# A change to a kernel

A Trainium2 kernel in raw Bass. Each change is traced through the code before it is run; then its result is given, and at the end why.

## The inputs

From the reference program:

~~~python
D_MODEL = 1024
BATCH = 1
SEQ = 512
DEPTH = 1
N_META = 16
BLOCK = 128
META_PAD = BLOCK - N_META
HEAD_DIM = 64
SB_HEADS = (D_MODEL // 2) // HEAD_DIM
RWKV_HEADS = (D_MODEL // 2) // HEAD_DIM
SB_WIDTH = SB_HEADS * HEAD_DIM
RWKV_WIDTH = RWKV_HEADS * HEAD_DIM
MIX_WIDTH = SB_WIDTH + RWKV_WIDTH
D_FF = 2816
W_LORA = 32
A_LORA = 32
G_LORA = 96
N_RWKV_COLS = 3 * RWKV_WIDTH + W_LORA + A_LORA + G_LORA
IN_COLS = 3 * SB_WIDTH + N_RWKV_COLS
RMS_EPS = 1e-6
LNX_EPS = 64e-5
GRID_W = 64
A_HEADS = 4
B_HEADS = 8
NA_ROWS_MAX = 8
NA_COLS = 16
C_HEADS = 8
C_KV_HEADS = 2
WINDOW = 128
T5_BUCKETS = 32
T5_MAX_DIST = 128
N_BRANCH = 3
BRANCH_W = 512
A_COLS = 3 * A_HEADS * 2 * HEAD_DIM
B_COLS = 3 * B_HEADS * HEAD_DIM
C_COLS = (C_HEADS + 2 * C_KV_HEADS) * HEAD_DIM
IN_COLS_2 = A_COLS + B_COLS + C_COLS
EPS = 1e-6
NEG = -1e30
_drawn_inputs = setup_inputs
def setup_inputs(seed=0):
    out = dict(first_inputs(seed))
    for name, value in second_inputs(seed + 1).items():
        if name != "x":
            out[name + "_2"] = value
    return out
def setup_inputs(seed=0):
    import zlib
    import numpy as np
    out = dict(_drawn_inputs(seed))
    spreads = {}
    factors = {'ffn1_norm': 4.651,
     'mix_norm': 2.909,
     'rwkv_w_up': 3.522,
     'rwkv_k_k': 20.167,
     'rwkv_k_a': 2.77,
     'rwkv_lnx_w': 21.291,
     'rwkv_lnx_b': 21.362,
     'ffn2_norm': 6.824,
     'lambda_q2_2': 4.614,
     'lambda_k2_2': 175.288,
     'subln_gain_2': 2.885,
     'sink_logits_2': 66.333,
     'norm_ffn2_2': 3.049}
    for name, (base, spread) in spreads.items():
        noise = np.random.default_rng([zlib.crc32(name.encode()), seed]).standard_normal(out[name].shape)
        drawn = base * np.exp(spread * noise) if base else spread * noise
        out[name] = __import__('jax').numpy.asarray(drawn.astype(out[name].dtype))
    for name, factor in factors.items():
        out[name] = (out[name] * factor).astype(out[name].dtype)
    return out
~~~

## The kernel

This version passes the check below. Parts that the changes do not touch are left out, as marked.

~~~python
import itertools
import math
from contextlib import ExitStack
import numpy as np
import concourse.bass as bass
from concourse import mybir
F32 = mybir.dt.float32
F32R = mybir.dt.float32r
ALU = mybir.AluOpType
ACT = mybir.ActivationFunctionType
AX = mybir.AxisListType
D = 1024
DT = D // 128
NM, SEQ = 16, 512
L = NM + SEQ
HALF = L // 2
DFF = 2816
FT = DFF // 128
HD = 64
EPS = 1e-6
# ... lines 21 to 23 left out
CH = 64
# ... lines 25 to 27 left out
FULL, REAL = "all tokens", "real tokens"
# ... lines 29 to 31 left out
FRONT = CH - NM
LP = FRONT + L
VECS = {}
def _vec_columns():
    at = 0
# ... lines 37 to 41 left out
        VECS[name] = at
        at += n
    return at
NVEC = _vec_columns()
# ... lines 46 to 49 left out
CHUNK = {name: C_CHUNK + 64 * i for i, name in enumerate(
# ... lines 51 to 119 left out
SEMAPHORES = (
    ["load", "cst", "eps", "small", "gate_up", "rows", "stored"]
    + [f"x{k}" for k in range(DT)] + [f"w_in{i}" for i in range(NR)]
    + ["w_hi", "w_lo", "w_used",
# ... lines 124 to 128 left out
       "ends", "chi", "rho", "bonus", "guard", "rec", "kk", "kappa", "kap", "beta",
       "cleared", "scored", "nb", "xc", "fscored", "turned", "bcv", "t1", "tu", "xv", "vh",
       "lt", "half", "pm", "corner", "ks", "rs", "solved", "sa", "updated", "outs", "grown", "state", "yb",
       "y_hi", "y_lo",        "rowc", "lam",
              "hank0", "hank1", "rpb0", "rpb1", "rpb2", "bias",
       "v_moved", "v_turn", "a_min", "a_sink", "a_sq", "f_scl"])
GOES_ON = {"m1": ("lora", 8), "m2": ("knorm", 4), "gated": ("rkb", 4), "a_z": ("sb_z", 24),
           "a_turn": ("sb_turn", 32), "a_val": ("sb_val", 4), "brow": ("xv", 9), "mean": ("sig", 4), "csq": ("asig", 4),
           "sdev": ("ksq", 4), "a_exp": ("sb_keep", 24), "a_sexp": ("tanh", 2), "a_pt": ("sb_pt", 32),
           "vr_root": ("dinv", 4), "g_sig": ("bcv", 18), "m_hi": ("vh", 9),
           "yh": ("kroot", 4), "cen": ("kn", 4), "srec": ("lw", 4), "nt1": ("ran", 4), "nt2": ("am", 4),
           "fin": ("kp", 4), "a_sum": ("sb_scan", 8), "vr_sum": ("sb_diff", 8),
# ... lines 141 to 146 stand in the diff
        self.engine, self.sems, self.passed = engine, sems, {}
    def wait_ge(self, name, value):
        if value > self.passed.get(name, 0):
            self.passed[name] = value
            self.engine.wait_ge(self.sems[name], value + GOES_ON.get(name, ("", 0))[1])
def taken_in_turn(takes, slots):
    at = {}
# ... lines 154 to 160 stand in the diff
ROWS_OF_GRID = "all tokens, halves of whole rows"
DOWN = list(range(0, DFF, SLOT))
def mixer_units():
    units = [("a", h, i) for h in range(4) for i in range(4)]
    for p in range(4):
        units += [("b", p, g) for g in range(4)]
        if p == 0:
            units.append(("root", 0, 0))
        elif p < 3:
# ... lines 170 to 239 left out
def build(nc, dram, out):
    ctx = ExitStack()
    with ctx:
        S = {name: ctx.enter_context(nc.semaphore("s_" + name)) for name in SEMAPHORES}
        S.update({name: S[old] for name, (old, _) in GOES_ON.items()})
        base = -(-nc.sbuf_base // 32) * 32
        total_cols = (nc.sbuf_usable_end - base) // 4
        names = set()
        def place(name, at, *shape, dtype=F32):
            n = -(-int(np.prod(shape)) // 8) * 8
            assert at % 8 == 0 and at + n <= total_cols, (name, at, n, total_cols)
            while name in names:
                name += "_"
            names.add(name)
            t = nc.alloc_sbuf_tensor_at(name, [128, *shape], dtype, offset=base + 4 * at)
            return t[tuple(slice(None) for _ in range(len(shape) + 1))], at + n
        X, at = place("X", 0, DT, L)
        WR, at = place("WR", at, NR, SLOT)
        WH, at = place("WH", at, NSPLIT, SLOT, dtype=F32R)
        WL, at = place("WL", at, NSPLIT, SLOT, dtype=F32R)
        CST, at = place("CST", at, NCONST)
        VEC, at = place("VEC", at, NVEC)
        RT, at = place("RT", at, L)
        TMP, at = place("TMP", at, 4, L)
        SM, at = place("SM", at, 64)
        ENDS, at = place("ENDS", at, 4, 1 + SEQ // CH)
        EPSV = SM[:, 62:64]
        RCOL = SM[:, 56:61]
        AT_N = at
# ... lines 269 to 277 stand in the diff
        QK, at = place("QK", KEEP, 8, L)
        V, at = place("V", at, 5, 512)
        AT_RKV = at
        GAP = AT_RKV - KEEP
        CHANNELS, at = place("CHANNELS", KEEP, GAP + 12 * LP)
        RKV = CHANNELS[:, GAP:].rearrange("p (a n) -> p a n", a=12)
        WA, at = place("WA", at, L)
        XG, AFTER_XG = place("XG", at, L)
        RAW, _ = place("RAW", AFTER_XG, 2, L + 1)
        LORA, _ = place("LORA", AFTER_XG + 4 * L, 2, 512)
        KEEPS, at = place("KEEPS", AT_N, 4, 1344)
        PROD, at = place("PROD", at, 1344)
        RENEW, at = place("RENEW", at, 1344)
        assert at <= FREE
        AFTER, _ = place("AFTER", AFTER_XG, 1792)
        TURNED = [TMP.rearrange("p a n -> p (a n)")[:, 0:1792], AFTER]
        KAPPA, BETA = (CHANNELS[:, 4 * LP * i:4 * LP * (i + 1)].rearrange("p (a n) -> p a n", a=4) for i in range(2))
        LORA_G, at = place("LORA_G", KEEP + 8 * LP, 512)
        ST, at = place("ST", at, 2, 4, HD)
# ... lines 297 to 299 left out
        DEC, at = place("DEC", AT_N, 4, L)
        T, at = place("T", at, 2, 6, L)
# ... lines 302 to 322 left out
        at = chunk_home(0, AT_N, None)
        at = chunk_home(1, at, None)
        at = chunk_home(2, at, 0)
        assert at <= FREE
        at = chunk_home(3, AFTER_BONUS, 768)
        assert at <= (total_cols - L) // 8 * 8
        RS, SA = (flat_tmp[:, 1536 + 256 * i:1792 + 256 * i].rearrange("p (a n) -> p a n", a=4) for i in range(2))
        STT, _ = place("STT", KEEP + 8 * LP + 1024, 4, HD)
        CEN, at = place("CEN", AFTER_BONUS, 2, L)
        SQ2, at = place("SQ2", at, 2, L)
        MEAN, at = place("MEAN", at, 2, L)
        YHI, _ = place("YHI", KEEP, DT, L, dtype=F32R)
        YLO, _ = place("YLO", AT_RKV, DT, L, dtype=F32R)
        QK2, at = place("QK2", FREE, 22, L)
        VA, at = place("VA", at, 5, 512)
        VB, at = place("VB", at, 5, 512)
        VC, AFTER_V = place("VC", at, 5, 128)
        ROWS, at = place("ROWS", AFTER_V, 2, NREL)
        HOT, at = place("HOT", at, NREL)
        TAB, at = place("TAB", at, 12)
        WIN, at = place("WIN", at, NREL)
        YL, at = place("YL", AFTER_V, 12, SEQ, dtype=F32R)
        VT, _ = place("VT", AFTER_V + 8 * SEQ - 64, 4, L)
        OA, _ = place("OA", AFTER_V + 8 * SEQ, 16, 128)
        VMB, at = place("VMB", at, 6, 128)
        STAT, at = place("STAT", at, 6, 5, 2)
        NSINK, at = place("NSINK", at, NH)
        NORMS, at = place("NORMS", at, 4, 16)
        SQUARED, at = place("SQUARED", at, 128)
        assert at <= total_cols
        flat = TMP.rearrange("p a n -> p (a n)")
        VBO = flat[:, 0:1536].rearrange("p (a n) -> p a n", a=3)
        YH, at = place("YH", FREE, 12, SEQ, dtype=F32R)
        MH, at = place("MH", at, DT, SEQ, dtype=F32R)
        ML, at = place("ML", at, DT, SEQ, dtype=F32R)
        assert at <= AFTER_V
        P, at = place("P", AT_N, 6, L)
        PT, at = place("PT", at, 2, 896)
        HANK, at = place("HANK", at, 2, 912)
        BIAS, at = place("BIAS", at, 3, 544)
        assert at <= FREE
        SINK = SM[:, 8:16]
        def cst(name, rows=128, cols=128):
            return CST[0:rows, CONSTS[name]:CONSTS[name] + cols]
        def vec(name, i=0, lo=0, hi=128):
            return VEC[lo:hi, VECS[name] + i:VECS[name] + i + 1]
        def pcols(pair, R, lo=0, hi=128):
# ... lines 370 to 376 left out
        def spans(pair, R):
            if R is FULL:
                return [(PS[:, 2 * pair + a, 0:HALF], a * HALF, (a + 1) * HALF) for a in range(2)]
            if R is ROWS_OF_GRID:
                return [(PS[:, 2 * pair, 0:272], 0, 272), (PS[:, 2 * pair + 1, NM:272], 272, L)]
            return [(PS[:, 2 * pair, 0:SEQ], NM, L)]
        plan = weight_plan(dram)
        U = unit_places(dram)
        scale = HD ** -0.5
        def ffn_takes(f):
            s = FFN[f][5]
            takes = []
            for m in range(FT):
# ... lines 390 to 395 stand in the diff
            first = [(("head", sem, 0), (sem, 1)), (("root", root), ("rt", ROOTS[root]))]
            return first + [(("head", sem, i), (sem, i + 1)) for i in range(1, 8)]
        def qk2_made(i):
# ... lines 399 to 401 left out
        pair_of = taken_in_turn(
            ffn_takes(0) + heads_takes(1, "qk") + value_takes("in_v", 5, "v_out")
            + [(("shift", i), ("sh_raw", i + 1)) for i in range(14)], 4)
        takes = []
        for g in range(2):
            for c in (2 * g, 2 * g + 1):
                takes += [(("lora", c, 0), ("sig", c + 1)), (("lora", c, 1), ("asig", c + 1))]
            takes += [(("ss", c), ("kroot", c + 1)) for c in (2 * g, 2 * g + 1)]
            takes += [(("bs", c), ("bonus", c + 1)) for c in (2 * g, 2 * g + 1)]
        pair_of.update(taken_in_turn(takes, 4))
        takes = []
        for g in range(2):
# ... lines 414 to 420 stand in the diff
        takes += [(("b_t", x), ("v_out2", 13)) for x in range(4)]
        takes += [(("head", "qk2", i), qk2_made(i)) for i in range(21, 26)] + value_takes("c_v", 18, "v_out2")
        takes += [(("lam",), ("lam", 3))]
        pair_of.update(taken_in_turn(takes, 4))
        takes = []
        for i in range(3 * DT):
            takes += [(("g_gate", i), ("g_scaled", i + 1)), (("g_branch", i), ("g_prod", i + 1))]
        takes += [(("w_out_2", m), ("w_added", DT + m + 1)) for m in range(DT)]
        takes += ffn_takes(3) + [(("root", 7), ("rt", ROOTS[7]))]
        pair_of.update(taken_in_turn(takes, 4))
        def ffn_tmp(f):
            return [(("h", f, m), ("h_lo", FT * f + m + 1)) for m in range(FT)]
# ... lines 433 to 439 stand in the diff
                      (("g", m, 2), ("m_lo", m + 1))]
        takes += square_tmp(6) + ffn_tmp(3) + square_tmp(7)
        tmp_of = taken_in_turn(takes, 4)
# ... lines 443 to 459 left out
        def pe_product(e, q, pair_name, parts, halves, R, done, ready=None):
# ... lines 461 to 463 left out
            for name, n in parts:
# ... lines 465 to 478 left out
                last.then_inc(S[done], 1)
        def norm_halves(k):
            return NHI[:, k, :], NLO[:, k, :]
        def tiles_in(R):
            return [(i, a, n) for i, (a, n) in enumerate(TOK) if R is FULL or i > 0]
        def pe_root(e, q, s, R):
            pair, free = pair_of["root", s]
            q.wait_ge("acc", 7 * s + 7)
# ... lines 487 to 490 left out
            last.then_inc(S["rsum"], 1)
        def pe_spread(e, q, s, R):
            pair, _ = pair_of["root", s]
            q.wait_ge("inv", s + 1)
# ... lines 495 to 498 left out
            last.then_inc(S["spread"], 1)
        def act_root(e, q, s, R):
            pair, _ = pair_of["root", s]
            first = tiles_in(R)[0][0]
            q.wait_ge("eps", 2)
            q.wait_ge("rsum", s + 1)
            e.activation(RCOL[:, first:5], PS[:, 2 * pair + 1, HALF + first:HALF + 5], ACT.Sqrt, bias=EPSV[:, 0:1],
                         scale=1.0 / D).then_inc(S["root"], 1)
        def act_spread(e, q, s, R):
            pair, _ = pair_of["root", s]
            q.wait_ge("spread", s + 1)
            e.activation(RT[:, NM:L], PS[:, 2 * pair, 0:SEQ], ACT.Copy).then_inc(S["rt"], 1)
            if R is FULL:
                e.activation(RT[:, 0:NM], PS[:, 2 * pair + 1, 0:NM], ACT.Copy).then_inc(S["rt"], 1)
        def dve_root(e, q, s, R):
            first = tiles_in(R)[0][0]
            q.wait_ge("root", s + 1)
            e.reciprocal(RCOL[:, first:5], RCOL[:, first:5]).then_inc(S["inv"], 1)
        def act_split(e, q, i):
            if i < len(plan):
# ... lines 519 to 521 left out
                e.activation(WH[:, i % NSPLIT, 0:w], WR[:, i % NR, 0:w], ACT.Copy).then_inc(S["w_hi"], 1)
        def dve_split(e, q, i):
            if i < len(plan):
                w = plan[i][1].shape[1]
                q.wait_ge("w_hi", i + 1)
                e.tensor_tensor(WL[:, i % NSPLIT, 0:w], WR[:, i % NR, 0:w],
                                WH[:, i % NSPLIT, 0:w].bitcast(F32), ALU.subtract).then_inc(S["w_lo"], 1)
        def act_square(e, q, s, k, R):
            if k == 0:
                q.wait_ge("rsum", s)
                e.activation(tcols(ACC, R), tcols(X[:, 0, :], R), ACT.Square).then_inc(S["sq"], 1)
            else:
                slot, free = tmp_of["sq", s, k]
                q.wait_ge(*free)
                e.activation(tcols(TMP[:, slot, :], R), tcols(X[:, k, :], R), ACT.Square).then_inc(S["sq"], 1)
        def pool_squares(e, q, s, R):
            for k in range(1, DT):
                slot, _ = tmp_of["sq", s, k]
                q.wait_ge("sq", DT * s + k + 1)
                q.wait_ge("acc", 7 * s + k - 1)
                e.tensor_tensor(tcols(ACC, R), tcols(ACC, R), tcols(TMP[:, slot, :], R),
                                ALU.add).then_inc(S["acc"], 1)
        def act_gained(e, q, gain, k, R):
            hi, x = tcols(NHI[:, k, :], R), tcols(X[:, k, :], R)
            e.activation(hi, x, ACT.Copy, scale=vec(gain, k)).then_inc(S["n_hi"], 1)
        def dve_gained(e, q, ng, gain, k, R):
            hi, lo, x = (tcols(t[:, k, :], R) for t in (NHI, NLO, X))
# ... lines 549 to 563 stand in the diff
                           lambda k: (HH[:, k, :], HL[:, k, :]), R, "w_used",
                           (lambda k: ("h_lo", FT * f + k + 1)) if m == 0 else None)
        def act_ffn(e, q, f, after):
            R, gate, up, down, ng, s = FFN[f]
            for m in range(FT):
# ... lines 569 to 579 stand in the diff
                e.activation(tcols(HH[:, m, :], R), tt, ACT.Copy).then_inc(S["h_hi"], 1)
            for m in range(DT):
                for a in DOWN:
                    act_split(e, q, U[down, m, a] + 2)
                q.wait_ge("added", DT * f + m + 1)
                after(m)
        def dve_ffn(e, q, f, after):
            R, gate, up, down, ng, s = FFN[f]
            for m in range(FT):
                slot, free = tmp_of["h", f, m]
# ... lines 590 to 596 stand in the diff
                q.wait_ge("rt", ROOTS[s])
                q.wait_ge(*free)
                e.tensor_tensor(tt, pcols(pair_of["gate", f, m][0], R), tcols(RT, R),
                                ALU.mult).then_inc(S["scaled"], 1)
                q.wait_ge("silu", done)
                q.wait_ge("w_used", U[up, m] + 1)
                e.tensor_tensor(tt, tt, pcols(pair_of["up", f, m][0], R), ALU.mult).then_inc(S["h1"], 1)
                q.wait_ge("h1", done)
                e.tensor_tensor(tt, tt, tcols(RT, R), ALU.mult).then_inc(S["h2"], 1)
# ... lines 606 to 615 stand in the diff
        def pe_final(e, q, s):
            pe_root(e, q, s, REAL)
            pe_spread(e, q, s, REAL)
        def dve_final(e, q, s, gain):
            dve_root(e, q, s, REAL)
            q.wait_ge("rt", ROOTS[s])
            for k in range(DT):
                e.scalar_tensor_tensor(out=X[:, k, NM:L], in0=X[:, k, NM:L], scalar=vec(gain, k), in1=RT[:, NM:L],
                                       op0=ALU.mult, op1=ALU.mult).then_inc(S["normed"], 1)
        def pe_values(e, q, name, cols):
            per = SLOT // cols
            taken = [pair_of[name, x] for x in range(3)]
# ... lines 628 to 642 left out
        def act_values(e, q, name, cols, dst, s, done):
# ... lines 644 to 647 left out
            q.wait_ge("rt", ROOTS[s])
            for t, (a, n) in enumerate(TOK):
                pair, _ = pair_of[name, t // 2]
                e.activation(dst[0:n, t, :], PS[0:n, 2 * pair + t % 2, 0:cols], ACT.Copy,
                             scale=RCOL[0:n, t:t + 1]).then_inc(S[done], 1)
        def dve_head(e, q, name, sem, i, dst, by, s):
            q.wait_ge("w_used", U[name] + 1)
            q.wait_ge("rt", ROOTS[s])
            e.scalar_tensor_tensor(out=tcols(dst, FULL), in0=pcols(pair_of["head", sem, i][0], FULL), scalar=by,
                                   in1=tcols(RT, FULL), op0=ALU.mult, op1=ALU.mult).then_inc(S[sem], 1)
        def dve_grid_head(e, q, name, i, at, by):
            pair, _ = pair_of["head", "qk2", i]
            q.wait_ge("w_used", U[name] + 1)
            q.wait_ge("rt", ROOTS[5])
# ... lines 662 to 688 left out
        def dve_project_1(e, q):
# ... lines 690 to 699 left out
            for i, name in enumerate(shift_1):
                dve_split(e, q, U[name] + 2)
                if i < 12:
                    rows, mu, dst = 128, vec("mu", i), RKV[:, i, FRONT:LP]
                elif i == 12:
                    rows, mu, dst = 64, vec("mu_wa", 0, 0, 64), WA[0:64, :]
                else:
                    rows, mu, dst = 96, vec("mu_g", 0, 0, 96), XG[0:96, :]
# ... lines 708 to 710 left out
                e.tensor_tensor(v2(RAW[0:rows, r, 1:L + 1]), pcols(pair_of["shift", i][0], FULL, 0, rows),
                                tcols(RT[0:rows, :], FULL), ALU.mult).then_inc(S["sh_raw"], 1)
# ... lines 713 to 715 left out
                e.tensor_tensor(TMP[0:rows, slot, :], RAW[0:rows, r, 0:L], RAW[0:rows, r, 1:L + 1],
                                ALU.subtract).then_inc(S["sh_diff"], 1)
                q.wait_ge("sh_diff", i + 1)
                e.scalar_tensor_tensor(out=dst, in0=TMP[0:rows, slot, :], scalar=mu, in1=RAW[0:rows, r, 1:L + 1],
                                       op0=ALU.mult, op1=ALU.add).then_inc(S["sh_mix"], 1)
# ... lines 721 to 774 left out
        def act_breaking(e, q):
# ... lines 776 to 778 left out
            for kind, p, x, y in sb_order:
                if kind == "z":
                    for half in range(2):
# ... lines 782 to 785 left out
                        e.activation(KEEPS[:, h % 4, a:b], PS[:, n % 4, 0:b - a], ACT.Sigmoid,
                                     scale=-1.0).then_inc(S["sb_keep"], 1)
# ... lines 788 to 848 left out
        def act_prepare(e, q):
            q.wait_ge("sb_copy", 4)
            for y, c in steps_4:
                LW, SIG, KN, INV, SQ, A = PREP[c]
                if y == 0:
                    q.wait_ge("beta", c - 1)
                    q.wait_ge("lora", 2 * c + 1)
                    e.activation(v2(SIG), two(pair_of["lora", c, 0][0]), ACT.Sigmoid,
                                 bias=vec("w0", c)).then_inc(S["sig"], 1)
                    q.wait_ge("lora", 2 * c + 2)
                    e.activation(v2(A), two(pair_of["lora", c, 1][0]), ACT.Sigmoid,
                                 bias=vec("a0", c)).then_inc(S["asig"], 1)
# ... lines 861 to 908 left out
                    e.tensor_tensor(KN, KN, LW, ALU.mult).then_inc(S["kk"], 1)
# ... lines 910 to 928 left out
                    e.tensor_tensor(KAPPA_T[:, c, 1:L], DEC[:, c, 0:L - 1], KN[:, 1:L], ALU.mult).then_inc(S["kappa"], 1)
                    q.wait_ge("kappa", 3 * c + 1)
                    e.tensor_copy(KAPPA_T[:, c, 0:1], KN[:, 0:1]).then_inc(S["kappa"], 1)
                    q.wait_ge("kappa", 3 * c + 2)
                    e.tensor_copy(KAPPA_T[:, c, NM:L:CH], KN[:, NM:L:CH]).then_inc(S["kappa"], 1)
                    q.wait_ge("kappa", 3 * c + 3)
                    e.tensor_tensor(A, A, KN, ALU.mult).then_inc(S["kap"], 1)
                    q.wait_ge("kap", c + 1)
                    e.tensor_tensor(BETA_T[:, c, :], A, INV, ALU.mult).then_inc(S["beta"], 1)
# ... lines 938 to 1080 left out
        def four(bank, w=64):
# ... lines 1082 to 1109 left out
        def dve_rwkv(e, q):
            for c, k in mixed_order:
# ... lines 1112 to 1119 left out
                if k == 1:
# ... lines 1121 to 1127 left out
                    ident = CST[:, CHUNK["ident"]:CHUNK["ident"] + CH].unsqueeze(1).broadcast_to([128, 8, CH])
# ... lines 1129 to 1146 left out
                    e.tensor_tensor(STT, four(chunk_bank["update", c][0]), ST[:, c % 2], ALU.add).then_inc(S["grown"], 1)
# ... lines 1148 to 1183 left out
        def act_head_norm(e, q):
# ... lines 1185 to 1188 left out
            for y, c in steps_6:
                i, yt = c % 2, Y[:, 4 + c, NM:L]
                if y == 1:
                    q.wait_ge("m1", c + 1)
                    q.wait_ge("fin", c - 1)
                    e.activation(MEAN[:, i, NM:L], PS[:, 2 * pair_of["m1", c][0], 0:SEQ], ACT.Copy,
                                 scale=1.0 / HD).then_inc(S["mean"], 1)
# ... lines 1196 to 1198 left out
                if y == 3:
                    q.wait_ge("m2", c + 1)
                    e.activation(MEAN[:, i, NM:L], PS[:, 2 * pair_of["m2", c][0], 0:SEQ], ACT.Sqrt, bias=EPSV[:, 1:2],
                                 scale=1.0 / HD).then_inc(S["sdev"], 1)
# ... lines 1203 to 1284 left out
        def act_project_2(e, q):
            for i, name in enumerate(heads_2):
# ... lines 1287 to 1293 left out
                if i == 20:
                    for t, cols in enumerate(grid_tiles):
                        n = cols.stop - cols.start
                        dst = VB[0:n, t, :] if t < 5 else VBO[:, t - 5, :]
# ... lines 1298 to 1406 left out
        def pe_mixers(e, q):
# ... lines 1408 to 1410 left out
            for u, step in mixer_order(units, "PE"):
                kind, h, i = u
                heads = kind in ("a", "b", "c")
                if step == "turn" and heads:
                    slot, n = p_slot(u), blocks_of(u)
# ... lines 1416 to 1442 left out
                if step == "values" and heads:
                    slot, n, o = place_of[u] % 2, blocks_of(u), out_of(u)
# ... lines 1445 to 1461 left out
                if step == "scores" and heads:
                    banks = score_banks(u)
                    if kind == "a":
                        for half in range(2):
                            cols = slice(half * HALF, (half + 1) * HALF)
                            if ahead(u, 1):
                                done = "a_sum" if half else "a_min"
# ... lines 1469 to 1484 left out
        def act_mixers(e, q):
            for u, step in mixer_order(units, "ACT"):
                kind, h, i = u
                heads = kind in ("a", "b", "c")
                if step == "pt" and heads:
                    slot, n = place_of[u] % 2, blocks_of(u)
# ... lines 1491 to 1529 left out
        def dve_soft(e, q, u):
            kind, h, i = u
            banks, slot = score_banks(u), p_slot(u)
# ... lines 1533 to 1535 left out
            if kind == "a":
                strip, loaded = strip_of(u)
                q.wait_ge(*loaded)
                for half in range(2):
                    cols = slice(half * HALF, (half + 1) * HALF)
                    bias = backwards(strip, 527 + 128 * i - half * HALF, [(1, HALF)])
# ... lines 1542 to 1576 left out
        def dve_mixers(e, q):
# ... lines 1578 to 1580 left out
            for u, step in mixer_order(units, "DVE"):
# ... lines 1582 to 1600 left out
                if step == "join" and kind == "a":
                    slot = p_slot(u)
# ... lines 1603 to 1611 left out
                if step == "join" and kind in ("b", "c"):
# ... lines 1613 to 1618 left out
                    e.reciprocal(stat(u, 4, 0, 2), stat(u, 2, 0, 2)).then_inc(S["a_inv"], 1)
# ... lines 1620 to 1622 left out
                if step == "finlo" and kind == "root":
                    q.wait_ge("vr_root", 1)
                    e.reciprocal(NORMS[:, 3, :], NORMS[:, 2, :]).then_inc(S["vr_inv"], 1)
                if step == "finlo" and kind == "fin":
                    q.wait_ge("yh", count["yh", h])
                    e.scalar_tensor_tensor(out=YL[:, h, :], in0=PS[:, 4, :], scalar=SM[:, 5:6],
                                           in1=YH[:, h, :].bitcast(F32), op0=ALU.mult,
                                           op1=ALU.subtract).then_inc(S["yl"], 1)
                if step == "yl" and kind in ("b", "c") and i == 3:
                    k = (4 if kind == "b" else 8) + h
                    q.wait_ge("yh", count["yh", k])
                    if kind == "b":
                        e.tensor_tensor(YL[:, k, :].rearrange("p (r c) -> p c r", r=8),
                                        PS[:, 6 + h % 2, :].rearrange("p (c r) -> p c r", r=8),
                                        YH[:, k, :].bitcast(F32).rearrange("p (r c) -> p c r", r=8),
                                        ALU.subtract).then_inc(S["yl"], 1)
                    else:
                        e.tensor_tensor(YL[:, k, :], PS[:, 6 + h % 2, :], YH[:, k, :].bitcast(F32),
                                        ALU.subtract).then_inc(S["yl"], 1)
        def sync_strip(e, q, kind, h):
# ... lines 1643 to 1650 left out
            for row, head, first, dims, at, n in pieces:
                src = bass.AP(tensor=bias_rows.tensor, offset=(row * 12 + head) * NREL + first, ap=[[1, 128]] + dims)
                dst = HANK[:, s % 2, at:at + n]
                if len(dims) == 2:
                    dst = dst.rearrange("p (a b) -> p a b", b=dims[1][1])
                e.dma_start(dst, src).then_inc(S["hank%d" % (s % 2)], 16)
        def sync_bias(e, q, b):
            if b >= 3:
                q.wait_ge("a_sum", count["a_sum", (("b", (b - 3) // 4, (b - 3) % 4), 1)])
            slot = BIAS[:, b % 3, 0:1]
# ... lines 1661 to 1684 left out
        def act_gates(e, q):
# ... lines 1686 to 1688 left out
            for m in range(DT):
# ... lines 1690 to 1697 left out
                e.activation(MH[:, m, :], tt, ACT.Copy).then_inc(S["m_hi"], 1)
        def dve_gates(e, q):
            for k in range(DT):
                dve_gained(e, q, 5, "norm_mix_2", k, REAL)
            for m in range(DT):
                for b in range(3):
# ... lines 1704 to 1716 left out
                    if b > 0:
                        q.wait_ge("g_prod", t + 1)
                        q.wait_ge("g_sum", 2 * m + b - 1)
                        e.tensor_tensor(tt, tt, TMP[:, tmp_of["g", m, b - 1][0], 0:SEQ], ALU.add).then_inc(S["g_sum"], 1)
                q.wait_ge("m_hi", m + 1)
                e.tensor_tensor(ML[:, m, :], tt, MH[:, m, :].bitcast(F32), ALU.subtract).then_inc(S["m_lo"], 1)
# ... lines 1723 to 1727 left out
        def sync_program(e):
            q = Waits(e, S)
            for k in range(DT):
                e.dma_start(X[:, k, NM:L], dram["x_real"][:, k, :]).then_inc(S["x%d" % k], 16)
                if k < 2:
                    sync_weights(e, q, k, k + 1)
            e.dma_start(CST[:, :], dram["consts"]).then_inc(S["cst"], 16)
# ... lines 1735 to 1738 left out
            for k in range(DT):
                q.wait_ge("normed", DT + k + 1)
                e.dma_start(out[:, k, :], X[:, k, NM:L]).then_inc(S["stored"], 16)
            q.wait_ge("stored", 16 * DT)
            q.wait_ge("rows", 16)
        def pool_program(e):
            q = Waits(e, S)
            q.wait_ge("load", 32)
            pool_squares(e, q, 0, FULL)
            q.wait_ge("cst", 16)
            pool_squares(e, q, 1, FULL)
            pool_breaking(e, q)
            pool_prepare(e, q)
            pool_rwkv(e, q)
            pool_squares(e, q, 2, REAL)
# ... lines 1754 to 1761 stand in the diff
            pool_squares(e, q, 7, REAL)
        def scalar_program(e):
            q = Waits(e, S)
            e.dma_start(VEC[:, :], dram["vecs"]).then_inc(S["load"], 16)
            e.dma_start(X[:, :, 0:NM], dram["meta_1"]).then_inc(S["load"], 16)
            q.wait_ge("load", 32)
            for k in range(DT):
# ... lines 1769 to 1771 left out
                act_gained(e, q, "ffn1_norm", k, FULL)
                act_square(e, q, 0, k, FULL)
            q.wait_ge("cst", 16)
            def to_mix(m):
                act_gained(e, q, "mix_norm", m, FULL)
                act_square(e, q, 1, m, FULL)
            def to_mix_2(m):
                act_gained(e, q, "norm_mix_2", m, FULL)
                act_square(e, q, 5, m, FULL)
            act_ffn(e, q, 0, to_mix)
            act_project_1(e, q)
            act_breaking(e, q)
            act_prepare(e, q)
# ... lines 1785 to 1798 stand in the diff
            act_gates(e, q)
            act_out(e, q, "w_out_2", "norm_ffn2_2", 6, DT)
            act_ffn(e, q, 3, lambda m: act_square(e, q, 7, m, REAL))
            act_root(e, q, 7, REAL)
            act_spread(e, q, 7, REAL)
        def tensor_program(e):
            q = Waits(e, S)
            q.wait_ge("load", 32)
            q.wait_ge("cst", 16)
            pe_ffn(e, q, 0)
            pe_project_1(e, q)
            pe_breaking(e, q)
            pe_prepare(e, q)
            pe_rwkv(e, q)
# ... lines 1813 to 1819 stand in the diff
            pe_gates(e, q)
            pe_out(e, q, "w_out_2", lambda k: (MH[:, k, :], ML[:, k, :]), lambda k: ("m_lo", k + 1))
            pe_ffn(e, q, 3)
            pe_final(e, q, 7)
        def vector_program(e):
            q = Waits(e, S)
            q.wait_ge("load", 32)
            e.memset(EPSV[:, 0:1], EPS).then_inc(S["eps"], 1)
            e.memset(EPSV[:, 1:2], LNX_EPS).then_inc(S["eps"], 1)
            for k in range(DT):
# ... lines 1830 to 1832 left out
                dve_gained(e, q, 0, "ffn1_norm", k, FULL)
            q.wait_ge("cst", 16)
            dve_ffn(e, q, 0, lambda m: dve_gained(e, q, 1, "mix_norm", m, FULL))
            dve_project_1(e, q)
            dve_breaking(e, q)
            dve_prepare(e, q)
# ... lines 1839 to 1849 stand in the diff
            dve_gates(e, q)
            dve_out(e, q, "w_out_2", "norm_ffn2_2", 6, DT)
            dve_ffn(e, q, 3, lambda m: None)
            dve_final(e, q, 7, "final_norm_2")
# ... lines 1854 to 1908 left out
    for n, at in (("a", 0), ("b", 1536)):
# ... lines 1910 to 1924 left out
        at = 8 * (first - SEEN[g])
# ... lines 1926 to 1939 left out
~~~

## The check

Each version is built for the chip and then run in the instruction-level simulator with its race detector on. The run must end, and the outputs must be finite and agree with the reference within bounds. A version can fail by a data race, a semaphore race, a deadlock, NaN or inf, wrong values, a read of memory that it has not written, or a refusal by the build. The simulator fills memory that was never written with NaN and refuses most reads of bytes that still belong to an earlier tile.

## Change 1, to the kernel above

~~~diff
--- before.py
+++ after.py
@@ -141,6 +141,8 @@
            "a_y": ("rk", 4), "a_den": ("chi", 4), "a_inv": ("rho", 4), "a_scl": ("bonus", 4),
            "a_nl": ("guard", 4), "vr_inv": ("rec", 4), "yl": ("ends", 8),
            "g_scaled": ("nb", 9), "g_prod": ("xc", 9), "g_sum": ("t1", 9), "m_lo": ("rs", 9),
+           "meta_gain": ("kk", 4), "meta_hi": ("dec", 4), "meta_sq": ("kap", 4), "meta_lo": ("beta", 4),
+           "meta_acc": ("kappa", 12), "two_w": ("fscored", 9), "folded": ("turned", 18), "both_gains": ("cleared", 4),
            "qk2": ("qk", 8), "v_out2": ("v_out", 5)}
 class Waits:
     def __init__(self, engine, sems):
@@ -154,7 +156,7 @@
     for i, (name, _) in enumerate(takes):
         at[name] = (i % slots, takes[i - slots][1] if i >= slots else ("load", 0))
     return at
-ROOTS = [2, 4, 5, 6, 8, 10, 11, 12]
+ROOTS = [2, 4, 5, 8, 7, 10, 11, 12]
 FFN = [(FULL, "ffn1_gate", "ffn1_up", "ffn1_down", 0, 0), (REAL, "ffn2_gate", "ffn2_up", "ffn2_down", 2, 2),
        (FULL, "ffn1_gate_2", "ffn1_up_2", "ffn1_down_2", 3, 4),
        (REAL, "ffn2_gate_2", "ffn2_up_2", "ffn2_down_2", 6, 6)]
@@ -269,9 +271,13 @@
         NHI, at = place("NHI", at, DT, L, dtype=F32R)
         NLO, at = place("NLO", at, DT, L, dtype=F32R)
         FREE = at
+        ACC_2, _ = place("ACC_2", total_cols // 8 * 8 - 2 * L, L)
         ACC, _ = place("ACC", (total_cols - L) // 8 * 8, L)
         HH, at = place("HH", FREE, FT, L, dtype=F32R)
         HL, at = place("HL", at, FT, L, dtype=F32R)
+        META, at = place("META", at, 2, DT, NM)
+        FOLD, at = place("FOLD", at, 24)
+        assert at <= total_cols // 8 * 8 - 2 * L
         PS = ctx.enter_context(nc.psum_tensor("PS", [128, 8, 512], F32))
         bias_rows = nc.dram_tensor("bias_rows", [2, 12, NREL], F32).ap()
         Y, KEEP = place("Y", FREE, DT, L)
@@ -390,6 +396,8 @@
                 takes.append((("gate", f, m), ("scaled", FT * f + m + 1)))
                 if m == 0:
                     takes.append((("root", s), ("rt", ROOTS[s])))
+                if f == 2 and m == 1:
+                    takes.append((("root", 3), ("rt", ROOTS[3])))
                 takes.append((("up", f, m), ("h1", FT * f + m + 1)))
             return takes + [(("down", f, m), ("added", DT * f + m + 1)) for m in range(DT)]
         def heads_takes(root, sem):
@@ -414,7 +422,7 @@
             for name, sem in (("m1", "mean"), ("m2", "sdev"), ("ggate", "fin")):
                 takes += [((name, c), (sem, c + 1)) for c in (2 * g, 2 * g + 1)]
         takes += [(("w_out", m), ("w_added", m + 1)) for m in range(DT)]
-        takes += ffn_takes(1) + [(("root", 3), ("rt", ROOTS[3]))] + ffn_takes(2)
+        takes += ffn_takes(1) + ffn_takes(2)
         takes += heads_takes(5, "qk2") + value_takes("a_v", 5, "v_out2")
         takes += [(("brow", x), ("rowc", 3)) for x in range(2)]
         takes += [(("head", "qk2", i), qk2_made(i)) for i in range(8, 21)]
@@ -433,7 +441,9 @@
         def square_tmp(s):
             return [(("sq", s, k), ("acc", 7 * s + k)) for k in range(1, DT)]
         takes = square_tmp(0) + ffn_tmp(0) + square_tmp(1) + [(("shift", i), ("sh_mix", i + 1)) for i in range(14)]
-        takes += square_tmp(2) + ffn_tmp(1) + square_tmp(3) + square_tmp(4) + ffn_tmp(2) + square_tmp(5)
+        takes += square_tmp(2) + ffn_tmp(1)
+        takes += [(("sq", s, k), ("acc", 21 + 2 * k - 4 + s)) for k in range(1, DT) for s in (3, 4)]
+        takes += ffn_tmp(2) + square_tmp(5)
         takes += [(("kept", x), ("a_val", 48)) for x in range(4)]
         for m in range(DT):
             takes += [(("g", m, 0), ("g_sum", 2 * m + 1)), (("g", m, 1), ("g_sum", 2 * m + 2)),
@@ -549,15 +559,110 @@
             q.wait_ge("n_hi", DT * ng + k + 1)
             e.scalar_tensor_tensor(out=lo, in0=x, scalar=vec(gain, k), in1=hi.bitcast(F32), op0=ALU.mult,
                                    op1=ALU.subtract).then_inc(S["n_lo"], 1)
+        GAINS, W_EPS, RCOL_1 = FOLD[:, 0:8], FOLD[:, 8:13], FOLD[:, 16:20]
+        TWO_PAIR = pair_of["root", 4][0]
+        NEW_SUMS = PS[:, 2 * TWO_PAIR + 1, HALF:HALF + 5]
+        OLD_SUMS = PS[:, 2 * TWO_PAIR + 1, HALF + 8:HALF + 12]
+        def act_to_meta(e, q, m):
+            e.activation(NHI[:, m, NM:L], X[:, m, NM:L], ACT.Copy, scale=GAINS[:, m:m + 1]).then_inc(S["n_hi"], 1)
+            for s, dst, gain in ((3, ACC, 1.0), (4, ACC_2, vec("final_norm", m))):
+                if m > 0:
+                    slot, free = tmp_of["sq", s, m]
+                    q.wait_ge(*free)
+                    dst = TMP[:, slot, :]
+                e.activation(dst[:, NM:L], X[:, m, NM:L], ACT.Square, scale=gain).then_inc(S["sq"], 1)
+            if m == 0:
+                q.wait_ge("meta_gain", 1)
+                e.activation(NHI[:, :, 0:NM], META[:, 0], ACT.Copy).then_inc(S["meta_hi"], 1)
+                e.activation(META[:, 1], X[:, :, 0:NM], ACT.Square).then_inc(S["meta_sq"], 1)
+        def dve_to_meta(e, q, m):
+            if m == 0:
+                q.wait_ge("small", 48)
+                gains = VEC[:, VECS["norm_ffn1_2"]:VECS["norm_ffn1_2"] + DT].unsqueeze(2).broadcast_to([128, DT, NM])
+                e.tensor_tensor(META[:, 0], X[:, :, 0:NM], gains, ALU.mult).then_inc(S["meta_gain"], 1)
+            q.wait_ge("n_hi", DT * 3 + m + 1)
+            e.scalar_tensor_tensor(out=NLO[:, m, NM:L], in0=X[:, m, NM:L], scalar=GAINS[:, m:m + 1],
+                                   in1=NHI[:, m, NM:L].bitcast(F32), op0=ALU.mult, op1=ALU.subtract).then_inc(S["n_lo"], 1)
+            if m == 1:
+                q.wait_ge("meta_hi", 1)
+                e.tensor_tensor(NLO[:, :, 0:NM], META[:, 0], NHI[:, :, 0:NM].bitcast(F32),
+                                ALU.subtract).then_inc(S["meta_lo"], 1)
+                q.wait_ge("meta_sq", 1)
+                e.tensor_reduce(ACC_2[:, 0:NM], META[:, 1].rearrange("p k n -> p n k"), axis=AX.X,
+                                op=ALU.add).then_inc(S["meta_acc"], 1)
+        def pool_to_meta(e, q):
+            for k in range(1, DT):
+                for s, dst in ((3, ACC), (4, ACC_2)):
+                    done = 21 + 2 * k - 4 + s
+                    slot, _ = tmp_of["sq", s, k]
+                    q.wait_ge("sq", 24 + 2 * k + s - 2)
+                    q.wait_ge("acc", done - 2 if k > 1 else 0)
+                    e.tensor_tensor(dst[:, NM:L], dst[:, NM:L], TMP[:, slot, NM:L], ALU.add).then_inc(S["acc"], 1)
+        def pe_two_roots(e, q):
+            _, free = pair_of["root", 4]
+            q.wait_ge("acc", 35)
+            q.wait_ge("meta_acc", 1)
+            q.wait_ge(*free)
+            for i, a, n in tiles_in(FULL):
+                last = e.matmul(NEW_SUMS[:, i:i + 1], ACC_2[:, a:a + 128], cst("ones", 128, 1), start=True, stop=True)
+            last.then_inc(S["rsum"], 1)
+            for i, a, n in tiles_in(REAL):
+                last = e.matmul(OLD_SUMS[:, i - 1:i], ACC[:, a:a + 128], cst("ones", 128, 1), start=True, stop=True)
+            last.then_inc(S["rsum"], 1)
+        def dve_two_roots(e, q):
+            q.wait_ge("rsum", 5)
+            e.tensor_copy(W_EPS[:, 0:1], EPSV[:, 0:1]).then_inc(S["two_w"], 1)
+            e.tensor_scalar(W_EPS[:, 1:5], OLD_SUMS, EPS / D, EPS * EPS, ALU.mult, ALU.add).then_inc(S["two_w"], 1)
+            q.wait_ge("two_w", 2)
+            e.scalar_tensor_tensor(out=RCOL, in0=NEW_SUMS, scalar=1.0 / D, in1=W_EPS, op0=ALU.mult,
+                                   op1=ALU.add).then_inc(S["folded"], 1)
+            q.wait_ge("root", 4)
+            e.reciprocal(RCOL, RCOL).then_inc(S["inv"], 1)
+            q.wait_ge("root", 5)
+            e.reciprocal(RCOL_1, RCOL_1).then_inc(S["inv"], 1)
+        def act_two_roots(e, q):
+            q.wait_ge("folded", 1)
+            e.activation(RCOL, RCOL, ACT.Sqrt).then_inc(S["root"], 1)
+            e.activation(RCOL_1, OLD_SUMS, ACT.Sqrt, bias=EPSV[:, 0:1], scale=1.0 / D).then_inc(S["root"], 1)
+        def pe_folded_spread(e, q):
+            q.wait_ge("inv", 4)
+            for i, a, n in tiles_in(FULL):
+                o = PS[:, 2 * TWO_PAIR, a - NM:a - NM + n] if i else PS[:, 2 * TWO_PAIR + 1, 0:NM]
+                last = e.matmul(o, RCOL[:, i:i + 1].broadcast_to([128, 128]), cst("ident", 128, n),
+                                start=True, stop=True)
+            last.then_inc(S["spread"], 1)
+        def act_folded_spread(e, q):
+            q.wait_ge("spread", 4)
+            e.activation(RT[:, NM:L], PS[:, 2 * TWO_PAIR, 0:SEQ], ACT.Copy).then_inc(S["rt"], 1)
+            e.activation(RT[:, 0:NM], PS[:, 2 * TWO_PAIR + 1, 0:NM], ACT.Copy).then_inc(S["rt"], 1)
+        def pe_old_spread(e, q):
+            pair, free = pair_of["root", 3]
+            q.wait_ge("inv", 5)
+            q.wait_ge(*free)
+            for i, a, n in tiles_in(REAL):
+                last = e.matmul(PS[:, 2 * pair, a - NM:a - NM + n], RCOL_1[:, i - 1:i].broadcast_to([128, 128]),
+                                cst("ident", 128, n), start=True, stop=True)
+            last.then_inc(S["spread"], 1)
+        def act_old_spread(e, q):
+            q.wait_ge("spread", 5)
+            e.activation(ACC_2[:, NM:L], PS[:, 2 * pair_of["root", 3][0], 0:SEQ], ACT.Copy).then_inc(S["rt"], 1)
         def pe_ffn(e, q, f):
             R, gate, up, down, ng, s = FFN[f]
             for m in range(FT):
+                if m == 0 and f == 2:
+                    q.wait_ge("meta_lo", 1)
                 pe_product(e, q, ("gate", f, m), [((gate, m), DT)], norm_halves, R, "w_used",
                            (lambda k: ("n_lo", DT * ng + k + 1)) if m == 0 else None)
-                if m == 0:
+                if m == 0 and f == 2:
+                    pe_two_roots(e, q)
+                elif m == 0:
                     pe_root(e, q, s, R)
+                if m == 1 and f == 2:
+                    pe_old_spread(e, q)
                 pe_product(e, q, ("up", f, m), [((up, m), DT)], norm_halves, R, "w_used")
-                if m == 0:
+                if m == 0 and f == 2:
+                    pe_folded_spread(e, q)
+                elif m == 0:
                     pe_spread(e, q, s, R)
             for m in range(DT):
                 pe_product(e, q, ("down", f, m), [((down, m, a), (min(a + SLOT, DFF) - a) // 128) for a in DOWN],
@@ -569,11 +674,17 @@
                 slot, _ = tmp_of["h", f, m]
                 tt = tcols(TMP[:, slot, :], R)
                 act_split(e, q, U[gate, m] + 2)
-                if m == 0:
+                if m == 0 and f == 2:
+                    act_two_roots(e, q)
+                elif m == 0:
                     act_root(e, q, s, R)
                 act_split(e, q, U[up, m] + 2)
-                if m == 0:
+                if m == 0 and f == 2:
+                    act_folded_spread(e, q)
+                elif m == 0:
                     act_spread(e, q, s, R)
+                if m == 1 and f == 2:
+                    act_old_spread(e, q)
                 q.wait_ge("scaled", FT * f + m + 1)
                 e.activation(tt, tt, ACT.Silu).then_inc(S["silu"], 1)
                 q.wait_ge("h2", FT * f + m + 1)
@@ -590,7 +701,9 @@
                 tt = tcols(TMP[:, slot, :], R)
                 done = FT * f + m + 1
                 dve_split(e, q, U[gate, m] + 2)
-                if m == 0:
+                if m == 0 and f == 2:
+                    dve_two_roots(e, q)
+                elif m == 0:
                     dve_root(e, q, s, R)
                 dve_split(e, q, U[up, m] + 2)
                 q.wait_ge("w_used", U[gate, m] + 1)
@@ -606,10 +719,16 @@
                 q.wait_ge("h_hi", done)
                 e.tensor_tensor(tcols(HL[:, m, :], R), tt, tcols(HH[:, m, :], R).bitcast(F32),
                                 ALU.subtract).then_inc(S["h_lo"], 1)
+                if f == 2 and 2 <= m < 2 + DT:
+                    q.wait_ge("rt", ROOTS[3])
+                    e.scalar_tensor_tensor(out=X[:, m - 2, NM:L], in0=X[:, m - 2, NM:L], scalar=vec("final_norm", m - 2),
+                                           in1=ACC_2[:, NM:L], op0=ALU.mult, op1=ALU.mult).then_inc(S["normed"], 1)
             for m in range(DT):
                 for a in DOWN:
                     dve_split(e, q, U[down, m, a] + 2)
                 q.wait_ge("w_used", U[down, m, DOWN[-1]] + 1)
+                if f >= 2:
+                    q.wait_ge("normed", DT)
                 e.scalar_tensor_tensor(out=tcols(X[:, m, :], R), in0=pcols(pair_of["down", f, m][0], R), scalar=0.5,
                                        in1=tcols(X[:, m, :], R), op0=ALU.mult, op1=ALU.add).then_inc(S["added"], 1)
                 after(m)
@@ -1754,8 +1873,7 @@
             q.wait_ge("sq", 3 * DT)
             q.wait_ge("n_lo", 3 * DT)
             e.dma_start(X[:, :, 0:NM], dram["meta_2"]).then_inc(S["small"], 16)
-            pool_squares(e, q, 3, REAL)
-            pool_squares(e, q, 4, FULL)
+            pool_to_meta(e, q)
             pool_squares(e, q, 5, FULL)
             pool_project_2(e, q)
             pool_squares(e, q, 6, REAL)
@@ -1785,14 +1903,7 @@
             act_rwkv(e, q)
             act_head_norm(e, q)
             act_out(e, q, "w_out", "ffn2_norm", 2, 0)
-            act_ffn(e, q, 1, lambda m: act_square(e, q, 3, m, REAL))
-            act_root(e, q, 3, REAL)
-            act_spread(e, q, 3, REAL)
-            q.wait_ge("small", 48)
-            for k in range(DT):
-                q.wait_ge("normed", k + 1)
-                act_gained(e, q, "norm_ffn1_2", k, FULL)
-                act_square(e, q, 4, k, FULL)
+            act_ffn(e, q, 1, lambda m: act_to_meta(e, q, m))
             act_ffn(e, q, 2, to_mix_2)
             act_project_2(e, q)
             act_mixers(e, q)
@@ -1813,7 +1924,6 @@
             pe_head_norm(e, q)
             pe_out(e, q, "w_out", lambda k: (YHI[:, k, :], YLO[:, k, :]), lambda k: ("y_lo", k + 1))
             pe_ffn(e, q, 1)
-            pe_final(e, q, 3)
             pe_ffn(e, q, 2)
             pe_project_2(e, q)
             pe_mixers(e, q)
@@ -1839,11 +1949,10 @@
             dve_rwkv(e, q)
             dve_head_norm(e, q)
             dve_out(e, q, "w_out", "ffn2_norm", 2, 0)
-            dve_ffn(e, q, 1, lambda m: None)
-            dve_final(e, q, 3, "final_norm")
-            q.wait_ge("small", 48)
-            for k in range(DT):
-                dve_gained(e, q, 3, "norm_ffn1_2", k, FULL)
+            e.tensor_tensor(GAINS, VEC[:, VECS["final_norm"]:VECS["final_norm"] + DT],
+                            VEC[:, VECS["norm_ffn1_2"]:VECS["norm_ffn1_2"] + DT], ALU.mult).then_inc(S["both_gains"], 1)
+            q.wait_ge("both_gains", 1)
+            dve_ffn(e, q, 1, lambda m: dve_to_meta(e, q, m))
             dve_ffn(e, q, 2, lambda m: dve_gained(e, q, 4, "norm_mix_2", m, FULL))
             dve_project_2(e, q)
             dve_mixers(e, q)
~~~

### Trace

1. Hunks in order.
 - `GOES_ON` gains eight names on old semaphores.
 - `ROOTS` becomes 2,4,5,8,7,10,11,12.
 - `ACC_2`, `META` and `FOLD` are placed in SBUF, with an assert.
 - `ffn_takes` moves root 3 behind gate 1 of f=2; the separate root 3 take goes.
 - The TMP takes for squares 3 and 4 alternate.
 - New helpers touch NHI, NLO, META, ACC, ACC_2, RCOL, FOLD and the banks of `TWO_PAIR`.
 - `pe_ffn`, `act_ffn` and `dve_ffn` branch at f=2; DVE normalises X at m=2..9 and waits `normed`.
 - The Pool, ACT, PE and DVE programs drop the old final norm and second gains.

2. Is the algebra right? With r1 = 1/sqrt(mean x² + eps), the second norm of x·g1·r1 gives a combined factor 1/sqrt(mean (x·g1)² + eps·(mean x² + eps)). `W_EPS[:, 1:5]` is `OLD_SUMS`·EPS/D + EPS², and `folded` adds `NEW_SUMS`/D. Column 0 takes EPS, because meta tokens skip the first norm. `GAINS` is g1·g2; META uses only g2. `Square` with `scale=vec("final_norm", m)` gives (x·g1)². The values agree.

3. Do the renamed semaphores start at their offsets? Printed totals: `kk` 1 per c gives 4, `kappa` 3 per c gives 12, `kap` and `beta` 4 each. No target was already taken in the printed table. The increments of `dec`, `fscored`, `turned` and `cleared` are left out, so their totals stay unverified.

4. Counts for squares. Before this phase `sq` is 24 and `acc` is 21. ACT m=0 makes `sq` 25 (ACC) and 26 (ACC_2); m=1 makes 27 and 28; m=7 makes 39 and 40. Pool k=1 waits 24+2+3-2=27 and then 28, raising `acc` to 22 and 23. k=4: waits 33 and 34, done 28 and 29, after own `acc` 26 and 27. k=7: waits 39 and 40, done 34 and 35. The `acc` wait of done-2 orders each accumulator's adds across Pool instructions. Squares 5 start at `sq` 40 and `acc` 35, as their formulas want.

5. TMP slots. The 14 takes are (3,1),(4,1),(3,2),(4,2),(3,3)... `(3,3)` is freed by `acc` 22, which is (3,1), and `(4,3)` by 23. The first four are freed by `h_lo` of f=1. The last four release `ffn_tmp(2)` at 32..35. This closes without a cycle, since Pool needs only `sq` already issued.

6. Could ACT overwrite ACC while PE still reads it for root 2? The k=0 square no longer waits `rsum` 3, but `act_root` for s=2 waited `rsum` 3 earlier on ACT. Ordered.

7. Meta columns. Pool issues the DMA to X[:, :, 0:NM] after `sq` 24 and `n_lo` 24. DVE m=0 waits `small` 48 and raises `meta_gain`; ACT waits that before reading META and X. DVE m=0 then waits `n_hi` 25, which ACT raises before its `meta_gain` wait, so the two do not block each other. DVE m=1 waits `meta_hi` and `meta_sq`. PE waits `meta_lo` before gate 0 and `meta_acc` before the sums. The tile at a=0 reads ACC_2 columns 0:128, written by both parts. All bytes have a writer.

8. Root counts. `rsum` 4 and 5, `root` 4 and 5, `inv` 4 and 5, `spread` 4 and 5. `rt`: from 5, the folded spread makes 6 and 7 (ROOTS[4]=7), the old spread makes 8 (ROOTS[3]=8); root 5 ends at 10. `act_square` for s=5 waits `rsum` 5. These agree.

9. Pairs at f=2: gate0 slot a, root4 a+1, up0 a+2, gate1 a+3, root3 a, up1 a+1, gate2 a+2. Root3 is freed by `scaled` 45, which DVE reaches with `rt` 7; up1 is freed by `rt` 7. PE runs gate0, sums, up0, folded spread, gate1, old spread, up1. ACT's `act_old_spread` waits `spread` 5, which needs `scaled` 45 and `inv` 5, neither of them behind that ACT wait. No deadlock.

10. Bank 2·TWO_PAIR+1 holds both sums. DVE reads finish before `folded`, then ACT runs Sqrt on RCOL (`root` 4) and only afterwards reads `OLD_SUMS` (`root` 5). DVE turns `root` 4 into `inv` 4, and `pe_folded_spread` waits only `inv` 4 before writing `PS[:, 2 * TWO_PAIR + 1, 0:NM]`. Is ACT's second read ordered before it? No semaphore says so. The columns are disjoint: 0:16 against 272:276. The Trainium skill's PSUM page warns that the collision is by bank and quadrant, not address. PE must first finish the whole up0 product, many matmuls, while ACT's read covers four columns directly behind its first activation. An actual overlap looks remote, and no byte is shared. This stays a possible finding under a detector that demands order per bank.

11. X update: DVE at m=2..9 waits `rt` 8, behind all squares and gains, and multiplies by final_norm and r1 in ACC_2. ACT overwrote ACC_2 after `spread` 5, which follows PE's reads. `normed` reaches 8 before the down additions; the store waits DT+k+1, unchanged. Good.

12. Space. HH and HL end at FREE+23232, META and FOLD at 23512; plus 1056 this asks for FREE+24568. The mixer layout already needs: VC end 17376, YL 23520, VMB 24288, STAT 24352, NSINK, NORMS 64, SQUARED 128, hence 24552 with an NSINK of 8 and 24568 with 24. The gap is at most 16 columns, 64 bytes; the total depends on unprinted NR, SLOT and NCONST, so the assert cannot be formed but is nearly implied.

13. Operand rules: each DVE instruction has at most one PSUM tensor input; Pool touches only SBUF; the GAINS write follows `dve_out` on DVE. FOLD, META and ACC_2 are reused by mixer tiles only after f=2.

14. Weighing: counts, values and slots agree. The riskiest access is the folded spread's write beside ACT's late `OLD_SUMS` read, held apart by the long up0 product and disjoint columns, not by a semaphore. A bank-strict detector would report B; an address-based one would not. The forecast leans narrowly to a pass.

Verdict before the run: it passes the check (chance of passing: 60 in 100).

### Result

The version failed with a data race.

~~~text
PsumBankConflict: PSUM bank conflict (core 0): PE WRITE(PS) and the earlier Activation READ(PS) both use PSUM bank 5, partitions 0-31, and nothing orders them: the earlier instruction is Activation instruction #543 and engine PE is only synchronized with Activation instructions through #542.
Prior Instruction I-2638 : ACT Activation out=[dt.float32@FOLD_66_set+16:[[24, 128], [1, 4]]] in=[dt.float32@PS_set+2832:[[4096, 128], [1, 4]], dt.float32@SM_57_set+62:[[64, 128], [1, 1]], 0.0009765625, 0] func=ActivationFunctionType.Sqrt  update:S[s_root]++1
Current Instruction I-13483 :  PE Matmult wait:S[s_inv]>=4 out=[dt.float32@PS_set+2560:[[4096, 128], [1, 16]]] in=[dt.float32@CST_53_set:[[1872, 128], [1, 16]], dt.float32@SM_57_set+56:[[64, 128], [0, 128]]] start_tensor_calc=True stop_tensor_calc=True tile_size=(128, 128) tile_position=(0, 0) 
~~~

## Trying a fix

Step 10 found this fault: Activation #543 is the `OLD_SUMS` Sqrt (PS+2832) raising `root` 5; the PE write (PS+2560, bank 5) waits `s_inv` >= 4, reaching only #542. A repair can wait for `inv` 5, which DVE raises after `root` 5 and PE needs later anyway.

~~~diff
--- before.py
+++ after.py
@@ -626,5 +626,5 @@
             e.activation(RCOL_1, OLD_SUMS, ACT.Sqrt, bias=EPSV[:, 0:1], scale=1.0 / D).then_inc(S["root"], 1)
         def pe_folded_spread(e, q):
-            q.wait_ge("inv", 4)
+            q.wait_ge("inv", 5)
             for i, a, n in tiles_in(FULL):
                 o = PS[:, 2 * TWO_PAIR, a - NM:a - NM + n] if i else PS[:, 2 * TWO_PAIR + 1, 0:NM]
~~~

`inv` 5 follows `root` 5, so the late read ends before PE writes bank 5. Neither ACT's second Sqrt nor DVE's second reciprocal waits for the folded spread, so no cycle appears; `pe_old_spread` already has its count. No semaphore total or space changes. The remaining risk is a second fault after this point, such as an unprinted total behind a renamed semaphore or a reused mixer region; the printed counts agree. Chance of passing: 85 in 100.

The patched version passed the check.

The run confirms that the missing order was the only fault the check finds; the patched version was not run on a chip. Waiting for `inv` 5 cures it, since DVE raises it only after `root` 5. It also holds the folded spread until DVE's reciprocal of `RCOL_1`, which the bank does not require, so that overlap is given up. `pe_old_spread` already waits `inv` 5 and needs no mending.

## Why change 1 failed

The deciding rule is in the Trainium skill's PSUM page: two engines may not touch one bank × quadrant at once, even at different addresses. Before the change, `act_root` read the sums once, so the `inv` that followed its `root` covered ACT's last read of that bank.

A chip is exposed: an overlap raises `PSUM_COLLISION` and can spoil the read. Whether the two would meet in time was not run.

The trace in hindsight. Step 10 found the exact pair and wrote "No semaphore says so", then let "An actual overlap looks remote, and no byte is shared" outweigh it. Neither the long up0 product nor disjoint columns can stand in for an order. Step 14 repeated this and chose a pass. `q.wait_ge("inv", 4)` beside the `root` 5 increment after the `OLD_SUMS` read was enough to forecast the failure.

Step 12 left the total open, since `NH` and other sizes are not printed; the build got past the assert.

Step 8's "These agree" is right for the counts but says nothing of which ACT instruction `inv` 4 covers. Steps 2, 4, 7 and 9 stand.

To carry over. When a change puts several results in one PSUM bank and quadrant, check that each access there, read or write, is ordered against every access there by another engine, not only against the one whose result it needs. Disjoint columns or a long stretch of PE work in between are no order.
